# A change to a kernel

A Trainium2 kernel in Tile for eight cores. Each change is traced through the code before it is run; then its result is given, and at the end why.

## The inputs

From the reference program:

~~~python
D_MODEL = 1024
BATCH = 1
SEQ = 1024
DEPTH = 2
GRID_W = 64
CTX_LEN = 256
EPS = 1e-6
ROPE_BASE = 10000.0
CONV_CH = 256
CONV_K = 31
RET_HEADS = 4
RET_DK = 64
RET_DV = 64
RET_CHUNK = 64
MLA_HEADS = 8
MLA_Q_RANK = 256
MLA_KV_RANK = 128
MLA_NOPE = 64
MLA_ROPE = 32
MLA_V = 64
D_MIX = CONV_CH + RET_HEADS * RET_DV + MLA_HEADS * MLA_V
PROJ_SIZES = (2 * CONV_CH, RET_HEADS * RET_DK, RET_HEADS * RET_DK, RET_HEADS * RET_DV, RET_HEADS * RET_DV,
              MLA_Q_RANK, MLA_KV_RANK, MLA_ROPE)
D_IN = 2 * CONV_CH + 2 * RET_HEADS * RET_DK + 2 * RET_HEADS * RET_DV + MLA_Q_RANK + MLA_KV_RANK + MLA_ROPE
D_FF = ((8 * D_MODEL // 3 + 255) // 256) * 256
ATTN_BLOCK = 128
kernel_name = "hybrid_conv_retention_mla_dit_block"
_drawn_inputs = setup_float32
def setup_float32(seed: int = 0) -> dict:
    key = jax.random.key(0)
    ks = iter(jax.random.split(key, 32))
    L = DEPTH
    def nrm(shape, scale):
        return jax.random.normal(next(ks), shape, jnp.float32) * scale
    def gain(n):
        return 1.0 + nrm((L, n), 0.02)
    base = jnp.log1p(-jnp.power(2.0, -5.0 - jnp.arange(RET_HEADS, dtype=jnp.float32)))
    return {
        "x": nrm((BATCH, SEQ, D_MODEL), 1.0),
        "c": nrm((BATCH, D_MODEL), 1.0),
        "ctx": nrm((BATCH, CTX_LEN, D_MODEL), 1.0),
        "c_ctx": nrm((D_MODEL,), 1.0),
        "mod_w": nrm((L, D_MODEL, 6 * D_MODEL), 0.5 * D_MODEL ** -0.5),
        "mod_b": nrm((L, 6 * D_MODEL), 0.02),
        "pre1_g": gain(D_MODEL),
        "post1_g": gain(D_MODEL),
        "pre2_g": gain(D_MODEL),
        "post2_g": gain(D_MODEL),
        "w_in": nrm((L, D_MODEL, D_IN), D_MODEL ** -0.5),
        "conv_w": nrm((L, CONV_K, CONV_CH), CONV_K ** -0.5),
        "conv_b": nrm((L, CONV_CH), 0.02),
        "conv_ln_g": gain(CONV_CH),
        "conv_ln_b": nrm((L, CONV_CH), 0.02),
        "ret_log_decay": base[None, None, :] * jnp.exp(nrm((L, 2, RET_HEADS), 0.1)),
        "ret_gn_g": gain(RET_HEADS * RET_DV),
        "mla_q_norm_g": gain(MLA_Q_RANK),
        "mla_w_uq": nrm((L, MLA_Q_RANK, MLA_HEADS * (MLA_NOPE + MLA_ROPE)), MLA_Q_RANK ** -0.5),
        "mla_kv_norm_g": gain(MLA_KV_RANK),
        "mla_w_ukv": nrm((L, MLA_KV_RANK, MLA_HEADS * (MLA_NOPE + MLA_V)), MLA_KV_RANK ** -0.5),
        "w_out": nrm((L, D_MIX, D_MODEL), D_MIX ** -0.5),
        "ffn_w_in": nrm((L, D_MODEL, 2 * D_FF), D_MODEL ** -0.5),
        "ffn_w_out": nrm((L, D_FF, D_MODEL), D_FF ** -0.5),
    }
def setup_float32(seed=0):
    import zlib
    import numpy as np
    out = dict(_drawn_inputs(seed))
    spreads = {}
    factors = {'pre1_g': 4.381,
     'post1_g': 6.546,
     'pre2_g': 5.027,
     'post2_g': 6.865,
     'conv_b': 5.706,
     'conv_ln_g': 35.566,
     'conv_ln_b': 36.165,
     'ret_gn_g': 8.0,
     'mla_q_norm_g': 8.0,
     'mla_kv_norm_g': 8.0}
    for name, (base, spread) in spreads.items():
        noise = np.random.default_rng([zlib.crc32(name.encode()), seed]).standard_normal(out[name].shape)
        drawn = base * np.exp(spread * noise) if base else spread * noise
        out[name] = __import__('jax').numpy.asarray(drawn.astype(out[name].dtype))
    for name, factor in factors.items():
        out[name] = (out[name] * factor).astype(out[name].dtype)
    return out
def setup_inputs():
    return {k: jnp.asarray(v).astype(jnp.bfloat16) for k, v in setup_float32(0).items()}
~~~

## The kernel

This version passes the check below. Parts that the changes do not touch are left out, as marked.

~~~python
import numpy as np
import concourse.bass as bass
import concourse.tile as tile
from concourse import mybir
F32 = mybir.dt.float32
F16 = mybir.dt.float16
BF = mybir.dt.bfloat16
ALU = mybir.AluOpType
ACT = mybir.ActivationFunctionType
AX = mybir.AxisListType
PSUM = bass.MemoryType.PSUM
RG = [list(range(8))]
EIGHT = ("core_a", "core_b", "hbm")
D = 1024
NT = 160
NL = 128
FF = 2816
EPS = 1e-6
MW = 8 * 128 + 2 * NT
SHW = 5 * 128 + 2 * NT + 3
def input_shard_spec():
    return {
        "x": (None, EIGHT, None),
        "ctx": (None, EIGHT, None),
        "c": (None, EIGHT),
        "c_ctx": (EIGHT,),
        "mod_w": (None, EIGHT, None),
    }
def _tables():
    per_core = []
    for r in range(8):
# ... lines 32 to 34 left out
        def rope_tab(width, parts):
            f = width // 4
            inv = 10000.0 ** (-np.arange(f) / f)
            cs, sn = np.ones((128, NT)), np.zeros((128, NT))
            for p in range(128):
                d = p % width
                pos = row if d < width // 2 else col
                ang = pos * inv[d % f]
# ... lines 43 to 59 left out
        cols += [np.broadcast_to(np.concatenate(v)[None], (128, 24)) for v in (df, db, mf, mb)]
        per_core.append(np.concatenate([np.broadcast_to(c, (128, c.shape[1])) for c in cols], axis=1))
# ... lines 62 to 77 left out
    shared = np.concatenate([ident, rot(64), rot(32), np.maximum(t - s, 0), np.maximum(s - t, 0),
                             np.broadcast_to(tl + 1, (128, NT)), np.broadcast_to(tr, (128, NT)),
                             127 - s, s, 31 - s], axis=1).astype(np.float16)
    return core, shared
def kernel(tc, ins, outs):
    nc = tc.nc
    V, S, G, T, Q = nc.vector, nc.scalar, nc.gpsimd, nc.tensor, nc.sync
# ... lines 85 to 92 left out
    with es:
        P = lambda name, bufs=1, **k: es.enter_context(tc.tile_pool(name=name, bufs=bufs, **k))
        cst = P("cst")
        ring = P("ring", 12)
        wk = P("wk", 2)
# ... lines 98 to 101 left out
        def mmt(name="mm"):
            return ps.tile([128, 512], F32, tag="mm", name=name)
        def stt_(name="st"):
            return pst.tile([128, 512], F32, tag="st", name=name)
        def acct(name="acc"):
            return pacc.tile([128, 512], F32, tag="acc", name=name)
        SYNC = mybir.DependencyInfo(mybir.DependencyClass.Sync, mybir.DependencyReason.DATA)
        def after(dma, gate):
            if gate is not None:
                tc.add_manual_dep(dma.ins, gate.ins.name, SYNC, reason="load after the exchange")
        def chunk(src, nk, n, gate=None, w=None):
            if w is None:
                w = ring.tile([128, 2048], BF, tag="w", name="w")
            wv = w[:, 0:nk * n].rearrange("p (k n) -> p k n", k=nk)
            after(Q.dma_start(wv, src.rearrange("(k p) n -> p k n", p=128)), gate)
# ... lines 117 to 134 stand in the diff
        dplus, dminus = sh[:, 384:512], sh[:, 512:640]
        tokf, tokb = sh[:, 640:800], sh[:, 800:960]
        scol = sh[:, 960:963]
        warm = cst.tile([128, 2], F32, name="warm")
        V.memset(warm[:], 0.0)
        S.activation(warm[:], warm[:], ACT.Tanh)
        PNAMES = (("pre1_g", 8), ("post1_g", 8), ("pre2_g", 8), ("post2_g", 8), ("conv_b", 2), ("conv_ln_g", 2),
                  ("conv_ln_b", 2), ("ret_gn_g", 2), ("mla_q_norm_g", 2), ("mla_kv_norm_g", 1))
        pa0 = cst.tile([64, 128], BF, name="pa0")
        Q.dma_start(pa0[0:48, :], ins["mod_b"][0, :].rearrange("(b p) -> b p", p=128))
        Q.dma_start(pa0[48:64, :], ins["pre1_g"][:, :].rearrange("l (b p) -> (l b) p", p=128))
        pa = cst.tile([70, 128], BF, name="pa")
        pb = cst.tile([48, 128], BF, name="pb")
        pc = cst.tile([124, 128], BF, name="pc")
        lgb = cst.tile([128, 16], BF, name="lgb")
        off = {"pre1_g": (0, 8)}
        def load_params():
            row = 0
            for n, nb in PNAMES[1:]:
                Q.dma_start(pa[row:row + 2 * nb, :], ins[n][:, :].rearrange("l (b p) -> (l b) p", p=128))
                off[n] = (16 + row, nb)
                row += 2 * nb
        ct = cst.tile([128, FC], F16, name="ct")
        RC, RS = ct[:, 0:160], ct[:, 160:320]
        MC, MS = ct[:, 320:480], ct[:, 480:640]
        hm = ct[:, 640:656]
        cdist = ct[:, 656:704].rearrange("p (d n) -> p d n", d=2)
        cmask = ct[:, 704:752].rearrange("p (d n) -> p d n", d=2)
        identb = cst.tile([128, 128], BF, name="identb")
        V.tensor_copy(identb[:], ident)
# ... lines 165 to 171 stand in the diff
        V.memset(mhalf[:], -0.5)
        PK = cst.tile([128, 1088], F16, name="PK")
        PVS = cst.tile([128, 1040], F16, name="PVS")
        PV = PVS[:, 0:528].rearrange("p (h e) -> p h e", h=8)
        GS = PVS[:, 528:1040].rearrange("p (s d b e) -> p s d b e", s=2, d=2, b=2)
        junk = cst.tile([1, 4], F16, name="junk")
        KEc = cst.tile([128, 4, 256], F16, name="KEc")
        KOc = cst.tile([128, 4, 256], F16, name="KOc")
# ... lines 180 to 184 left out
        for ke, ko in ((PKE, PKO), (KEc, KOc)):
            G.memset(ke[96:128, :, :], 1.0)
            G.memset(ko[0:32, :, :], 0.0)
            G.memset(ko[0:1, :, :], 1.0)
        G.memset(QO[0:32, :, :], 0.0)
        G.memset(PV[:, :, 64:66], 1.0)
        G.memset(VVc[:, :, :, 64:66], 1.0)
        onesm = cst.tile([128, 128], F16, name="onesm")
        V.memset(onesm[:], 1.0 / 256)
        sc = cst.tile([128, 2], F32, name="sc")
        S.activation(sc[:], c2[:], ACT.Tanh, scale=0.5)
        sc1 = cst.tile([128, 2], F32, name="sc1")
        V.scalar_tensor_tensor(sc1[:], sc[:], 1.0, c2[:], ALU.add, ALU.mult)
        scv = cst.tile([128, 2], F16, name="scv")
        V.tensor_scalar(scv[:], sc1[:], 0.5, None, ALU.mult)
        MOD = cst.tile([128, 2, 48, 2], F32, name="MOD")
        def mod_part(l, g, dst):
# ... lines 202 to 216 stand in the diff
            T.transpose(tp[:, 128 * b:128 * (b + 1)], xin[:, 128 * b:128 * (b + 1)], identb[:])
        for b in range(0, 8, 2):
# ... lines 219 to 225 stand in the diff
        CW = cst.tile([128, 124], F32, name="CW")
        def tr_to(dst, src, n):
            t = ps.tile([128, 1024], BF, tag="mm", name="tp")
            T.transpose(t[:, 0:n], src[0:n, :], identb[0:n, 0:n])
            V.tensor_copy(dst, t[:, 0:n])
        t = ps.tile([128, 1024], BF, tag="mm", name="tp")
        T.transpose(t[:, 0:64], pa0[:, :], identb[0:64, 0:64])
        V.tensor_copy(MB[:, 0:48], t[:, 0:48])
        V.tensor_copy(PT[:, 0:16], t[:, 48:64])
# ... lines 235 to 241 stand in the diff
        def scaled(n, l, f, name):
            o = cst.tile([128, off[n][1]], F32, name=name)
            V.tensor_scalar(o[:], par(n, l), f, None, ALU.mult)
            return o
        def coef_a(l, gname, blk, name):
            o = cst.tile([128, 8, 2], F32, name=name)
            V.tensor_scalar(o[:], MOD[:, l, blk:blk + 8, :], 1.0, None, ALU.add)
            V.tensor_tensor(o[:], o[:], par(gname, l).unsqueeze(2).broadcast_to([128, 8, 2]), ALU.mult)
            return o
        def coef_g(l, gname, blk, name):
            o = cst.tile([128, 8, 2], F32, name=name)
            V.tensor_tensor(o[:], MOD[:, l, blk:blk + 8, :], par(gname, l).unsqueeze(2).broadcast_to([128, 8, 2]), ALU.mult)
# ... lines 254 to 256 left out
        def load_uqkv(l):
            wq_ = ring.tile([128, 2048], BF, tag="w", name="w")
            wq = wq_[:, 0:1536].rearrange("p (k n) -> p k n", k=2)
            Q.dma_start(wq, ins["mla_w_uq"][l].rearrange("(k p) n -> p k n", p=128))
            wkv_ = ring.tile([128, 2048], BF, tag="w", name="w")
            wkv = wkv_[:, 0:1024].rearrange("p (h e) -> p h e", h=8)
            Q.dma_start(wkv, ins["mla_w_ukv"][l].rearrange("p (h e) -> p h e", h=8))
            return wq, wkv
        def arrange(wq, wkv, krc):
            krw = wk.tile([128, 8, 4, 32], BF, tag="krw", name="krw", bufs=1)
            V.tensor_copy(krw[:], krc[:, :, 128:160].unsqueeze(2).broadcast_to([128, 8, 4, 32]))
            wk2 = wk.tile([128, 8, 64], BF, tag="wk2", name="wk2", bufs=1)
            wq2 = wk.tile([128, 2, 768], BF, tag="wuq2", name="wuq2", bufs=1)
# ... lines 270 to 277 left out
        def load_win(l, gate=None):
            out = {}
            for i, (a, b) in enumerate(win_order):
                if a < 0:
                    out[a] = load_uqkv(l)
                else:
                    out[a] = chunk(ins["w_in"][l, :, a:b], 8, b - a, gate=gate if i == 1 else None)
                if i == 0 and l == 0:
                    Q.dma_start(ct[:], core_tab[bass.ds(pid, 1), :, :].rearrange("o p f -> (o p) f"))
                    Q.dma_start(lgb[:], ins["ret_log_decay"][:, :, :].rearrange("l d h -> (l d h)").rearrange("(o n) -> o n", o=1).broadcast_to([128, 16]))
                    Q.dma_start(pc[:], ins["conv_w"][:, :, :].rearrange("l k (b p) -> (l k b) p", p=128))
                    load_params()
                    Q.dma_start(pb[:], ins["mod_b"][1, :].rearrange("(b p) -> b p", p=128))
            return out
        mp1 = cst.tile([128, 160], F32, name="mp1")
        mg1 = wk.tile([128, 8, 160], F32, tag="yp", name="mg1", bufs=1)
        def load_rest(gate):
            for i, (l, g) in enumerate(((0, 1), (0, 2), (1, 0), (1, 1), (1, 2))):
                load_mod(l, g, gate if i == 0 else None)
        def mod_send():
            for i, (l, g) in enumerate(((0, 1), (0, 2), (1, 0), (1, 1), (1, 2))):
                mod_part(l, g, mp1[:, 32 * i:32 * (i + 1)])
            gather(mg1[:], mp1[:])
        def mod_recv():
            V.reduce_sum(MOD[:, 0, 16:48, :], mg1[:, :, 0:64].rearrange("p r (b v) -> p b v r", v=2), axis=AX.X)
            V.reduce_sum(MOD[:, 1, :, :], mg1[:, :, 64:160].rearrange("p r (b v) -> p b v r", v=2), axis=AX.X)
            V.tensor_tensor(MOD[:, 0, 16:48, :], MOD[:, 0, 16:48, :], MB[:, 16:48].unsqueeze(2).broadcast_to([128, 32, 2]), ALU.add)
            V.tensor_tensor(MOD[:, 1, :, :], MOD[:, 1, :, :], MB[:, 48:96].unsqueeze(2).broadcast_to([128, 48, 2]), ALU.add)
        def build_decay(l):
            Mk = wk.tile([128, 4, 128], F16, tag="Mk", name="Mk", bufs=1)
            for h in range(4):
                e = wk.tile([128, 128], F32, tag="mke", name="mke")
                V.tensor_scalar(e[:], dminus, lg[:, l * 8 + 4 + h:l * 8 + 5 + h], None, ALU.mult)
                V.scalar_tensor_tensor(e[:], dplus, lg[:, l * 8 + h:l * 8 + h + 1], e[:], ALU.mult, ALU.add)
# ... lines 312 to 314 left out
            for d in range(2):
                for b in range(2):
                    S.activation(XI[:, d, b, :], (tokf, tokb)[d], ACT.Exp, scale=lgp[:, l, d, b:b + 1])
                    cv = co[:, :, :, d, b].rearrange("p n c -> p (n c)")
                    S.activation(cv, cdist[:, d, :], ACT.Exp, scale=lgp[:, l, d, b:b + 1])
                    V.tensor_tensor(cv, cv, cmask[:, d, :], ALU.mult)
            ze = wk.tile([128, 4, 4], F32, tag="ze", name="ze", bufs=1)
            for i, (d, c) in enumerate(((0, 0), (1, 1), (0, 2), (1, 1))):
                np_ = 128 if i < 2 else 32
                S.activation(ze[0:np_, i, :], lg[0:np_, l * 8 + 4 * d:l * 8 + 4 * d + 4], ACT.Exp, scale=scol32[0:np_, c:c + 1])
            return Mk, XI, co, ze
        def build_diag(l, mid=None):
            dg = one.tile([128, 31, 2, 128], F16, tag="dg", name="dg")
            for k in range(31):
                for b in range(2):
                    i = (l * 31 + k) * 2 + b
                    e = V if (2 * k + b) % (3 - l) == 0 else G
# ... lines 332 to 335 left out
        def sums(acc, sq, b, nb, width, n):
            T.matmul(acc[:, 0:1], sq[:, 0:128], inv[n][:], start=(b == 0), stop=(b == nb - 1 and width == 128))
            if width > 128:
                T.matmul(acc[:, 1:2], sq[:, 32:160], inv[n][:], start=False, stop=(b == nb - 1))
        def rstd(acc, width, name, eps=EPS):
            ne = 2 if width > 128 else 1
            v = wk.tile([128, 2], F32, tag="rv", name=name)
            V.tensor_scalar(v[:, 0:ne], acc[:, 0:ne], eps, None, ALU.add)
            r = wk.tile([128, 2], F32, tag="rr", name=name)
            G.tensor_tensor(r[:, 0:ne], v[:, 0:ne], mhalf[:, 0:ne], ALU.pow)
            dgr = wk.tile([128, NT], F16, tag="dgr", name=name)
            V.tensor_scalar(dgr[:, 0:128], ident, r[:, 0:1], None, ALU.mult)
            if width > 128:
                V.tensor_scalar(dgr[:, 128:160], ident[:, 96:128], r[:, 1:2], None, ALU.mult)
            bt = stt_()
# ... lines 351 to 364 stand in the diff
            V.tensor_tensor(t[:, 0:width], xT[:, b, 0:width], r[:, 0:width], ALU.mult)
            for v, (c0, c1) in enumerate(SEG):
                if c1 > width:
                    continue
                if on_v:
# ... lines 370 to 381 stand in the diff
                T.matmul(out, w[:, k, c0:c0 + m], h[:, k, 0:width], start=(k == 0), stop=(k == 7))
        def gemm_k(groups, h, width):
            for k in range(8):
                for outs_ in groups:
# ... lines 386 to 405 stand in the diff
            if width > 128:
                V.tensor_scalar(dgr[:, 128:160], ident[:, 96:128], r[:, 1:2], None, ALU.mult)
            bt = stt_()
            T.matmul(bt[:, 0:width], ones[:], dgr[:, 0:width], start=True, stop=True)
            return bt
        def residual_mod(yp, acc, width, eps, A, l, shblk):
            ne = 2 if width > 128 else 1
            v = wk.tile([128, 2], F32, tag="rv", name="ry")
# ... lines 414 to 429 stand in the diff
                e.tensor_tensor(yp[:, b, 0:width], yp[:, b, 0:width], rr[:, 0:width], ALU.mult)
                e.tensor_tensor(xT[:, b, 0:width], xT[:, b, 0:width], yp[:, b, 0:width], ALU.add)
            for b in (0, 1):
                upd(V, rb, b)
            rx = spread(r2, width, "rx")
            h = wk.tile([128, 8, NT], F16, tag="h", name="h", bufs=1)
            for b in range(8):
                if b in (3, 5, 7):
                    upd(G, rs, b)
                elif b > 1:
                    upd(V, rb, b)
                apply_mod(h, b, rx, A, l, shblk, width, b in (3, 7))
            return h
        win = load_win(0, mgate)
        wprep = arrange(*win[-1], win[1792])
        h = modulated(A1[0], 0, 0, NT)
        hops = dict(lastop)
        def behind_h():
            st = contextlib.ExitStack()
            st.enter_context(tc.issue_after(hops["V"].ins))
            st.enter_context(tc.issue_after(hops["S"].ins))
# ... lines 451 to 453 left out
        G.memset(sL[:], 0.0)
        G.memset(sC[:], 0.0)
# ... lines 456 to 468 left out
        for l in range(2):
# ... lines 470 to 485 left out
            two = lambda q: q[:, 0:320].rearrange("p (b t) -> p b t", b=2)
            t, tcq_ = mmt(), mmt()
            tv, tcq = two(t), two(tcq_)
            for k in range(8):
                for out, w_, c0, wd, i in ((tv[:, 0], w, 0, NT, 0), (tv[:, 1], krwv, 0, NT, 1), (tcq[:, 0, 0:W], win[1536], 0, W, 0), (tcq[:, 1, 0:W], win[1536], 128, W, 1)):
                    T.matmul(out, w_[:, k, c0:c0 + 128], h[:, k, 0:wd], start=(k == 0 and i == 0), stop=(k == 7 and i == 1))
            sq = wk.tile([128, NT], BF, tag="sq", name="sq", bufs=3)
            S.activation(sq[:], tv[:, 0], ACT.Square)
            acc = acct()
            sums(acc, sq, 0, 1, NT, 128)
            accq = acct()
            for b in range(2):
                sq = wk.tile([128, NT], BF, tag="sq", name="sq", bufs=3)
                S.activation(sq[:, 0:W], tcq[:, b, 0:W], ACT.Square)
                sums(accq, sq, b, 2, W, 256)
# ... lines 501 to 505 left out
            r = rstd(acc, NT, "rckv")
            rq_ = rstd(accq, W, "rcq")
# ... lines 508 to 512 left out
            S.copy(krr[:], tv[:, 1])
            t3 = acct()
            T.matmul(t3[:, 0:NT], rot32, krr[:], start=True, stop=True)
            ckf = wk.tile([128, NT], F32, tag="ckf", name="ckf", bufs=1)
            V.tensor_scalar(ckf[:], tv[:, 0], kvg[:, 0:1], None, ALU.mult)
            ckn = wk.tile([128, NT], F16, tag="ckn", name="ckn", bufs=1)
            V.tensor_tensor(ckn[:], ckf[:], r[:, 0:NT], ALU.mult)
            V.tensor_tensor(cqn[:, :, 0:W], cqf[:, :, 0:W], rq_[:, 0:W].unsqueeze(1).broadcast_to([128, 2, W]), ALU.mult)
            tau, tag_ = mmt(), mmt()
            tuv, tgv = two(tau), two(tag_)
# ... lines 523 to 525 left out
            S.activation(th[:, :, 0:W], tgv[:, :, 0:W], ACT.Tanh, scale=0.5)
            YP = wk.tile([128, 2, 220], F16, tag="YP", name="YP", bufs=1)
            V.scalar_tensor_tensor(YP[:, :, 15:143], th[:, :, 0:128], 1.0, tuv[:, :, 0:128], ALU.add, ALU.mult)
            ev = GE[:].rearrange("p (s g b t) -> p s g b t", s=2, g=2, b=2)
            if not last:
                V.scalar_tensor_tensor(YP[:, :, 173:205], th[:, :, 128:160], 1.0, tuv[:, :, 128:160], ALU.add, ALU.mult)
# ... lines 532 to 538 left out
            t4 = acct()
            for j in range(4):
                T.matmul(t4[:, 128 * j:128 * j + 128], wk2[:, 2 * j:2 * j + 2, :], ckn[:, 0:128], start=True, stop=True)
            t5 = acct()
# ... lines 543 to 548 left out
            V.tensor_tensor(kro[:], ta[:], tb[:], ALU.add)
            V.tensor_copy(PKE[64:96], kro[64:96, 0:128].unsqueeze(1).broadcast_to([32, 4, 128]))
            V.tensor_copy(PKO[32:64], kro[32:64, 0:128].unsqueeze(1).broadcast_to([32, 4, 128]))
# ... lines 552 to 559 left out
            if l == 0:
                with behind_h():
                    V.tensor_copy(hm32[:], hm)
                for i in range(16):
                    G.tensor_scalar(HL[:, i, :], ident, hm32[:, i:i + 1], 1.0, ALU.mult, ALU.mult)
            S.copy(PV[:, :, 0:64], t5[:].rearrange("p (h e) -> p h e", h=8))
            scl = 96.0 ** -0.5
            for half in range(2):
                t = mmt()
                tv = t[:, 0:320].rearrange("p (b t) -> p b t", b=2)
                for i in range(2):
                    j = 2 * half + i
                    for k in range(2):
                        T.matmul(tv[:, i, 0:W], wuq[:, k, 128 * j:128 * j + 128], cqn[:, k, 0:W], start=(k == 0), stop=(k == 1))
                S.activation(QE[0:64, 2 * half:2 * half + 2, 0:W], tv[0:64, :, 0:W], ACT.Copy, scale=scl)
                S.activation(QO[64:128, 2 * half:2 * half + 2, 0:W], tv[64:128, :, 0:W], ACT.Copy, scale=scl)
            t = mmt()
            tv = t[:, 0:320].rearrange("p (b t) -> p b t", b=2)
            for i in range(2):
                for k in range(2):
                    T.matmul(tv[:, i, 0:W], wuq[:, k, 512 + 128 * i:640 + 128 * i], cqn[:, k, 0:W], start=(k == 0), stop=(k == 1))
            raw = wk.tile([128, 2, NT], F16, tag="raw", name="raw", bufs=1)
            S.activation(raw[:, :, 0:W], tv[:, :, 0:W], ACT.Copy, scale=scl)
            t = mmt()
            tv = t[:, 0:320].rearrange("p (b t) -> p b t", b=2)
            T.matmul(tv[:, :, 0:W], rot32, raw[:, :, 0:W], start=True, stop=True)
            ra = wk.tile([128, 2, NT], F16, tag="ra", name="ra", bufs=1)
            V.tensor_tensor(ra[:, :, 0:W], raw[:, :, 0:W], MC[:, 0:W].unsqueeze(1).broadcast_to([128, 2, W]), ALU.mult)
            rb = wk.tile([128, 2, NT], F16, tag="rb", name="rb", bufs=1)
            V.tensor_tensor(rb[:, :, 0:W], tv[:, :, 0:W], MS[:, 0:W].unsqueeze(1).broadcast_to([128, 2, W]), ALU.mult)
            rq = wk.tile([128, 2, NT], F16, tag="rq", name="rq", bufs=1)
            V.tensor_tensor(rq[:, :, 0:W], ra[:, :, 0:W], rb[:, :, 0:W], ALU.add)
# ... lines 592 to 595 left out
            def rope64(src, dst, scale, width):
                raw = wk.tile([128, 2, NT], F16, tag="raw", name="raw", bufs=1)
                S.activation(raw[:, :, 0:width], src, ACT.Copy, scale=scale)
                tr = mmt()
# ... lines 600 to 602 left out
                V.tensor_tensor(a[:, :, 0:width], raw[:, :, 0:width], RC[:, 0:width].unsqueeze(1).broadcast_to([128, 2, width]), ALU.mult)
                b = wk.tile([128, 2, NT], F16, tag="rb", name="rb", bufs=1)
                V.tensor_tensor(b[:, :, 0:width], trv[:, :, 0:width], RS[:, 0:width].unsqueeze(1).broadcast_to([128, 2, width]), ALU.mult)
                V.tensor_tensor(dst, a[:, :, 0:width], b[:, :, 0:width], ALU.add)
            tkk, tvv = mmt(), mmt()
            tkv, tvw = two(tkk), two(tvv)
# ... lines 609 to 618 left out
            tt = ps.tile([128, 1024], F16, tag="mm", name="tp")
# ... lines 620 to 629 left out
            for d in range(2):
                V.tensor_tensor(kz[:, d, :].rearrange("p (h e) -> p h e", h=4), tt[:, 256:512].rearrange("p (h e) -> p h e", h=4),
                                ze[:, d, :].unsqueeze(2).broadcast_to([128, 4, 64]), ALU.mult)
                V.tensor_tensor(kzc[:, d, :].rearrange("p (h e) -> p h e", h=4), tt[0:32, 768:1024].rearrange("p (h e) -> p h e", h=4),
                                ze[0:32, 2 + d, :].unsqueeze(2).broadcast_to([32, 4, 64]), ALU.mult)
            for src, (kk, v_) in enumerate(((kz, vt), (kzc, vc))):
                t = mmt()
# ... lines 637 to 645 left out
            def gate_x3():
                gates.append(G.tensor_copy(junk[0:1, 0:1], RVS[0:1, 7, 0:1]))
# ... lines 648 to 653 left out
            mix = wk.tile([128, 8, NT], F16, tag="mix", name="mix", bufs=1)
            if l == 0:
                load_rest(sgate)
            wout = [chunk(ins["w_out"][l, :, 256 * i:256 * (i + 1)], 8, 256, gate=sgate if l == 1 and i == 0 else None) for i in range(4)]
            prod = []
            for n in range(2 if last else 3):
                pr = wk.tile([128, 8, 4, 64], F16, tag="pr", name="pr", bufs=3)
                src = 0 if n == 0 else 1
                G.tensor_tensor(pr[:], RVS[:, :, 528 + 256 * src:784 + 256 * src].rearrange("p c (q e) -> p c q e", q=4),
                                     co[:, n].rearrange("p c d b -> p c (d b)").unsqueeze(3).broadcast_to([128, 8, 4, 64]), ALU.mult)
# ... lines 664 to 669 left out
            def halo():
                t = mmt()
# ... lines 672 to 732 left out
            def probs_a(par_, j):
                Kc, QT, kr0, row0, kr1, o0 = SIDE[par_]
                Pt = wk.tile([128, MW], F16, tag="Pt", name="Pt")
                pv = Pt[:, 1024:1344].rearrange("p (b t) -> p b t", b=2)
                t = stt_()
                tv = t[:, 0:320].rearrange("p (b t) -> p b t", b=2)
# ... lines 739 to 750 left out
            def mix_v(par_, j, Pt, pv):
# ... lines 752 to 755 left out
                if not last:
                    av = accc[32 * par_:32 * par_ + 32, 0:264].rearrange("p (j e) -> p j e", j=4)
                    for kb in (8, 9):
                        T.matmul(av[:, j, 0:65], pv[:, kb - 8, 128:160], VVc[:, kb - 8, hh, 0:65], start=(kb == 8 and j == 0), stop=(kb == 9 and j == 3), tile_position=(0, 32 * par_))
                for kb in range(8):
                    T.matmul(accv[:, j, 0:65], Pt[:, 128 * kb:128 * kb + 128], RVS[:, kb, 66 * hh:66 * hh + 65], start=False, stop=(kb == 7 and j == 3))
            def finish(a, np0, np_, dst, par_):
# ... lines 763 to 765 left out
                V.tensor_tensor(dst, accv[:, :, 0:64], rc[np0:np0 + np_].broadcast_to([np_, 4, 64]), ALU.mult)
            max_head(0, 0, (0, 1))
            ctx_k(0)
            V.tensor_copy(KEc[64:96].rearrange("p j (r t) -> p j r t", r=8), RK[64:96, :, 1056:1088].unsqueeze(1).broadcast_to([32, 4, 8, 32]))
            ctx_k(1)
            V.tensor_copy(KOc[32:64].rearrange("p j (r t) -> p j r t", r=8), RK[32:64, :, 1056:1088].unsqueeze(1).broadcast_to([32, 4, 8, 32]))
            halo()
            max_head(0, 1, (0, 1))
            tq_ = mmt()
            tqv = two(tq_)
# ... lines 776 to 791 left out
            V.tensor_tensor(a_[:, :, 0:W], qraw[:, :, 0:W], RC[:, 0:W].unsqueeze(1).broadcast_to([128, 2, W]), ALU.mult)
            trq = mmt()
            trv = two(trq)
            T.matmul(trv[:, :, 0:W], rot64, qraw[:, :, 0:W], start=True, stop=True)
            b_ = wk.tile([128, 2, NT], F16, tag="rb", name="rb", bufs=1)
            V.tensor_tensor(b_[:, :, 0:W], trv[:, :, 0:W], RS[:, 0:W].unsqueeze(1).broadcast_to([128, 2, W]), ALU.mult)
# ... lines 798 to 800 left out
            def gate_gemm():
                gt_.append(two(mmt()))
                for b in range(2):
                    gemm8(gt_[0][:, b, 0:W], win[1280], 128 * b, 128, h, W)
            def gate_act():
                S.activation(thg[:, :, 0:W], gt_[0][:, :, 0:W], ACT.Tanh, scale=0.5)
                V.scalar_tensor_tensor(sg[:, :, 0:W], thg[:, :, 0:W], 1.0, gt_[0][:, :, 0:W], ALU.add, ALU.mult)
            def q_rot():
                V.tensor_tensor(qT[:, :, 0:W], a_[:, :, 0:W], b_[:, :, 0:W], ALU.add)
                for d in range(2):
                    V.tensor_tensor(qx[:, d, :, 0:W], qT[:, :, 0:W], XI[:, d, :, 0:W], ALU.mult)
            def ret_scores():
                Sr = wk.tile([128, 4, 128], F16, tag="Sr", name="Sr", bufs=1)
                for i in range(2):
                    t = mmt()
# ... lines 816 to 819 left out
                if not last:
                    Src = wk.tile([32, 4, 32], F16, tag="Src", name="Src", bufs=1)
                    for i in range(2):
                        t = mmt()
# ... lines 824 to 830 left out
            def conv_some(n):
                if not conv_t:
                    conv_t.append(mmt())
                cv = two(conv_t[0])
# ... lines 835 to 840 left out
            def conv_bias():
                cv = two(conv_t[0])
                for b in range(2):
                    V.tensor_scalar(cd[:, b, 0:W], cv[:, b, 0:W], par("conv_b", l)[:, b:b + 1], None, ALU.add)
                    G.tensor_copy(cdh[:, b, 0:W], cd[:, b, 0:W])
            def conv_mean():
                acc = mmt()
                for b in range(2):
                    T.matmul(acc[:, 0:W], onesm[:], cdh[:, b, 0:W], start=(b == 0), stop=(b == 1))
                sqs = []
                for b in range(2):
                    V.tensor_tensor(cd[:, b, 0:W], cd[:, b, 0:W], acc[:, 0:W], ALU.subtract)
                    sq = wk.tile([128, NT], BF, tag="sq", name="sq", bufs=3)
                    S.activation(sq[:, 0:W], cd[:, b, 0:W], ACT.Square)
                    sqs.append(sq)
                return sqs
            def conv_z(b, r):
# ... lines 858 to 860 left out
                S.activation(th[:, 0:W], zt[:, 0:W], ACT.Tanh, scale=0.5, bias=lnb05[:, b:b + 1])
                return zt, th
            def conv_fin(b, zz):
                zt, th = zz
                V.tensor_scalar(zt[:, 0:W], zt[:, 0:W], 0.5, lnb05[:, b:b + 1], ALU.mult, ALU.add)
                V.scalar_tensor_tensor(mix[:, b, 0:W], th[:, 0:W], 1.0, zt[:, 0:W], ALU.add, ALU.mult)
            def state(idx, dst):
                t = mmt()
                n_ = 0
                for i in idx:
                    for c in range(8):
                        T.matmul(t[:, 0:256], ident, prod[i][:, c].rearrange("p q e -> p (q e)"), start=(n_ == 0), stop=(n_ == 8 * len(idx) - 1))
                        n_ += 1
                tq = t[:, 0:256].rearrange("p (d b e) -> p d b e", d=2, b=2)
                V.tensor_copy(dst[0:64, :, :, 0, :], tq[0:64])
                V.tensor_copy(dst[64:128, :, :, 1, :], tq[64:128])
            def ret_out(o_, np_, Ss, v_, c0, st_):
# ... lines 878 to 883 left out
                for n_, (o1, l1, r1) in enumerate(ops):
                    T.matmul(o1, l1, r1, start=(n_ == 0), stop=(n_ == 7))
            def gn_a(a, np_):
                av = a[0:np_, 0:256].rearrange("p (h e) -> p h e", h=4)
                mu = wk.tile([128, 4, 1], F32, tag="mu", name="mu")
                V.reduce_sum(mu[0:np_], av, axis=AX.X)
                V.tensor_scalar(mu[0:np_], mu[0:np_], 1.0 / 64, None, ALU.mult)
                d = wk.tile([128, 4, 64], F32, tag="gd", name="gd")
                V.tensor_tensor(d[0:np_], av, mu[0:np_].broadcast_to([np_, 4, 64]), ALU.subtract)
                d2 = wk.tile([128, 4, 64], F32, tag="gd2", name="gd2")
                S.activation(d2[0:np_], d[0:np_], ACT.Square)
                return d, d2
            def gn_b(d, d2, np_):
                vr = wk.tile([128, 4, 1], F32, tag="vr", name="vr")
                V.reduce_sum(vr[0:np_], d2[0:np_], axis=AX.X)
                V.tensor_scalar(vr[0:np_], vr[0:np_], 1.0 / 64, EPS, ALU.mult, ALU.add)
                vq = wk.tile([128, 4, 1], F32, tag="vq", name="vq")
                G.tensor_tensor(vq[0:np_], vr[0:np_], mhalf[0:np_, :].unsqueeze(2), ALU.pow)
                return vq
            def gn_c(d, vr, np_):
                yr = wk.tile([128, 4, 64], F16, tag="yr", name="yr")
                V.tensor_tensor(yr[0:np_], d[0:np_], vr[0:np_].broadcast_to([np_, 4, 64]), ALU.mult)
# ... lines 906 to 913 left out
            for i, (par_, js) in enumerate(steps):
                for n, j in enumerate(js):
# ... lines 916 to 933 left out
                    Pt, pv = probs_a(par_, j)
# ... lines 935 to 940 left out
                    if i == 3 and n == 1:
                        ro = acct("ro")
                        ret_out(ro[:, 0:256], 128, Sr, vt, 0, sL)
                        g0 = gn_a(ro, 128)
                        if not last:
                            roc = mmt("roc")
# ... lines 947 to 955 left out
                    probs_b(par_, j, Pt, 1)
                    pend = (par_, j, Pt, pv)
                    if i == 3 and n == 0:
                        cacc = mmt()
                        for b in range(2):
                            sums(cacc, sqs[b], b, 2, W, 256)
                        if l == 0:
                            mod_recv()
                    if i == 3 and n == 1:
                        r = rstd(cacc, W, "rln")
# ... lines 966 to 984 left out
            tt = ps.tile([128, 1024], F16, tag="mm", name="tp")
            ttv = tt[:, 0:640].rearrange("p (b t) -> p b t", b=4)
            for b in range(4):
                T.transpose(ttv[:, b, 0:128], att[:, 2 * b:2 * b + 2, :].rearrange("p h e -> p (h e)"), ident)
                if not last:
                    for p_ in range(2):
                        T.transpose(ttv[64 * p_:64 * p_ + 64, b, 128:160], attc[32 * p_:32 * p_ + 32, b, :], ident[32 * p_:32 * p_ + 32, 32 * p_:32 * p_ + 32], tile_position=(32 * p_, 64 * p_))
            S.copy(mix[:, 4:8, 0:W], ttv[:, :, 0:W])
            conv_fin(1, zts[1])
            tt = ps.tile([128, 1024], F16, tag="mm", name="tp")
# ... lines 995 to 999 left out
            for b in range(2):
                V.scalar_tensor_tensor(mix[:, 2 + b, 0:W], ttv[:, b, 0:W], gn05[:, b:b + 1], sg[:, b, 0:W], ALU.mult, ALU.mult)
            if l == 0:
                GP1 = {0: coef_g(0, "post1_g", 16, "GP1_0")}
            mla.close()
            if l == 0:
                GP1[1] = coef_g(1, "post1_g", 16, "GP1_1")
                A2 = {0: coef_a(0, "pre2_g", 32, "A2_0"), 1: coef_a(1, "pre2_g", 32, "A2_1")}
                GP2 = {0: coef_g(0, "post2_g", 40, "GP2_0"), 1: coef_g(1, "post2_g", 40, "GP2_1")}
                A1[1] = coef_a(1, "pre1_g", 8, "A1_1")
# ... lines 1010 to 1023 stand in the diff
            spare = []
            def load_ahead():
                if last:
                    spare.append(one.tile([128, 3, 2048], BF, tag="dg", name="sp1"))
                    t_ = one.tile([128, 4, 2048], BF, tag="RVS", name="sp2")
                    for n in range(7):
                        d_ = spare[0][:, n] if n < 3 else t_[:, n - 3]
                        ahead.append(chunk(ins["ffn_w_out"][1, 256 * n:256 * (n + 1), :], 2, 1024, w=d_))
                else:
                    t_ = one.tile([128, 4, 2048], BF, tag="RVS", name="sp2")
                    for n, (k0, k1, i) in enumerate(((0, 8, 0), (8, 16, 0), (16, 22, 0), (0, 8, 1))):
                        ahead.append(chunk(ins["ffn_w_out"][0, 128 * k0:128 * k1, 256 * i:256 * (i + 1)], k1 - k0, 256, w=t_[:, n]))
            for c in range(11):
                if c == (4 if last else 3):
                    load_ahead()
                wu = chunk(ins["ffn_w_in"][l, :, 256 * c:256 * (c + 1)], 8, 256)
                wg = chunk(ins["ffn_w_in"][l, :, FF + 256 * c:FF + 256 * (c + 1)], 8, 256)
                for m in range(2):
                    t = mmt()
                    tv = t[:, 0:320].rearrange("p (b t) -> p b t", b=2)
                    gemm8(tv[:, 1, 0:W], wg, 128 * m, 128, h, W)
                    gemm8(tv[:, 0, 0:W], wu, 128 * m, 128, h, W)
                    s_ = wk.tile([128, NT], F32, tag="silu", name="silu", bufs=3)
                    fS = S.activation(s_[:, 0:W], tv[:, 1, 0:W], ACT.Tanh, scale=0.5)
                    s2 = wk.tile([128, NT], F32, tag="silu2", name="silu2", bufs=3)
                    V.scalar_tensor_tensor(s2[:, 0:W], s_[:, 0:W], 1.0, tv[:, 1, 0:W], ALU.add, ALU.mult)
                    fV = V.tensor_tensor(hid[:, 2 * c + m, 0:W], tv[:, 0, 0:W], s2[:, 0:W], ALU.mult)
# ... lines 1051 to 1058 left out
            yp = wk.tile([128, 8, NT], F32, tag="yp", name="yp", bufs=1)
            acc = acct()
            for i in range(4):
                ws = [ahead.pop(0) if ahead else chunk(ins["ffn_w_out"][l, 128 * k0:128 * k1, 256 * i:256 * (i + 1)], k1 - k0, 256) for k0, k1 in ((0, 8), (8, 16), (16, 22))]
                for m in range(2):
                    t = mmt()
                    for k in range(22):
                        T.matmul(t[:, 0:W], ws[k // 8][:, k % 8, 128 * m:128 * m + 128], hid[:, k, 0:W], start=(k == 0), stop=(k == 21))
                    post(t[:, 0:W], 2 * i + m, GP2[l], yp, acc, W)
            win = load_win(1)
            h = residual_mod(yp, acc, W, 4 * EPS, A1[1], 1, 0)
        GD = wk.tile([128, 8, 128], F16, tag="Pt", name="GD")
# ... lines 1071 to 1073 left out
        GPb = wk.tile([128, 1024], F32, tag="yp", name="GPb", bufs=1)
        identf = cst.tile([128, 128], F32, name="identf")
        V.tensor_copy(identf[:], ident)
        for hf in range(2):
            t = acct()
            for i in range(4):
                T.transpose(t[:, 128 * i:128 * i + 128], xT[:, 4 * hf + i, 0:128], identf[:])
            S.copy(xtok[:, 512 * hf:512 * hf + 512], t[:])
            t = acct()
            T.matmul(t[:], ones[:], GD[:, 4 * hf:4 * hf + 4, :], start=True, stop=True)
            S.copy(GPb[:, 512 * hf:512 * hf + 512], t[:])
        yt = [mmt(), mmt()]
        for c in range(11):
            w = ahead.pop(0) if ahead else chunk(ins["ffn_w_out"][1, 256 * c:256 * (c + 1), :], 2, 1024)
# ... lines 1088 to 1092 left out
        fo = wk.tile([128, 1024], BF, tag="Pt", name="fo")
        for hf in range(2):
            scr = wk.tile([128, 512], BF, tag="cqf", name="scr", bufs=1)
            S.activation(scr[:], yt[hf][:], ACT.Square, accum_out=ss[:, hf:hf + 1])
        sv = wk.tile([128, 2], F32, tag="rv", name="sv")
        V.tensor_tensor(sv[:, 0:1], ss[:, 0:1], ss[:, 1:2], ALU.add)
        V.tensor_scalar(sv[:, 0:1], sv[:, 0:1], 1.0 / D, 4 * EPS, ALU.mult, ALU.add)
        sr = wk.tile([128, 2], F32, tag="rr", name="sr")
        G.tensor_tensor(sr[:, 0:1], sv[:, 0:1], mhalf[:, 0:1], ALU.pow)
        for hf in range(2):
# ... lines 1103 to 1105 left out
            (V if hf else G).tensor_tensor(fo[:, cs], o_[:], xtok[:, cs], ALU.add)
        fas = [one.tile([128, 8, 512], BF, tag=("RK", "RVS")[hf], name=f"fa{hf}") for hf in range(2)]
# ... lines 1108 to 1112 left out
        for hf, cs in enumerate(halves):
            fa = fas[hf]
            Q.dma_start(outs[0][0].rearrange("(r p) n -> p r n", p=128)[:, :, cs], fa[:])
~~~

## The check

Each version is built for the chip and then run in the instruction-level simulator with its race detector on. The run must end, and the outputs must be finite and agree with the reference within bounds. A version can fail by a data race, a semaphore race, a deadlock, NaN or inf, wrong values, a read of memory that it has not written, or a refusal by the build. The simulator fills memory that was never written with NaN and refuses most reads of bytes that still belong to an earlier tile. Tile gives a tile its slot at its first write; tiles of one tag take their slots in the order in which the code first writes them, while other ready work may be reordered; a deadlock over slots is found when the kernel is built. The race detector takes semaphore waits and drains, with what follows from them, as order. Queue order serves between TensorE's matmuls and transposes, except in the row-tile case below; on another engine it does not order a compute instruction's write after an earlier compute instruction's read, whatever the distance. It also counts as data races, when nothing orders them, two engines on one PSUM bank and 32-partition quadrant, reads included; two matmuls from different row tiles of one tiling mode into one bank and quadrant; and two Pool instructions in which different Q7 cores both read or both write the same 16 partitions, the cores being counted from each operand's start partition. A wait on an engine's compute instruction covers its earlier compute instructions. Most reads of SBUF or PSUM bytes last written under another tensor's name are refused, padding included.

## Change 1, to the kernel above

~~~diff
--- before.py
+++ after.py
@@ -117,18 +117,18 @@
             return wv
         es.enter_context(tc.manual_schedule(engines={ET.Pool, ET.SP}))
         c2 = cst.tile([128, 2], BF, name="c2")
-        Q.dma_start(c2[:, 0:1], ins["c"][0, :].rearrange("(p o) -> p o", o=1))
-        Q.dma_start(c2[:, 1:2], ins["c_ctx"][:].rearrange("(p o) -> p o", o=1))
         mw = {}
         def load_mod(l, g, gate=None):
             w = ring.tile([128, 2048], BF, tag="w", name="w")
             after(Q.dma_start(w[:], ins["mod_w"][l, :, 2048 * g:2048 * (g + 1)]), gate)
             mw[l, g] = w
+        load_mod(0, 0)
+        Q.dma_start(c2[:, 0:1], ins["c"][0, :].rearrange("(p o) -> p o", o=1))
+        Q.dma_start(c2[:, 1:2], ins["c_ctx"][:].rearrange("(p o) -> p o", o=1))
         xin = wk.tile([128, 1024], BF, tag="Pt", name="xin")
         Q.dma_start(xin[:], ins["x"][0])
-        cin = wk.tile([32, 1024], BF, tag="Pt", name="cin")
-        Q.dma_start(cin[:], ins["ctx"][0])
-        load_mod(0, 0)
+        cin = wk.tile([128, 1024], BF, tag="Pt", name="cin")
+        Q.dma_start(cin[96:128, :], ins["ctx"][0])
         sh = cst.tile([128, SHW], F16, name="sh")
         S.dma_start(sh[:], shared_tab[:, :])
         ident, rot64, rot32 = sh[:, 0:128], sh[:, 128:256], sh[:, 256:384]
@@ -165,7 +165,7 @@
         ones = cst.tile([128, 128], F16, name="ones")
         V.memset(ones[:], 1.0)
         inv = {}
-        for n_ in (1024, 128, 256):
+        for n_ in (1024, 512, 128, 256):
             inv[n_] = cst.tile([128, 1], BF, name=f"inv{n_}")
             V.memset(inv[n_][:], 1.0 / n_)
         mhalf = cst.tile([128, 4], F32, name="mhalf")
@@ -202,15 +202,21 @@
             t = mmt()
             for b in range(16):
                 T.matmul(t[:, 2 * b:2 * b + 2], mw[l, g][:, 128 * b:128 * (b + 1)], scv[:], start=True, stop=True)
-            V.tensor_copy(dst, t[:, 0:32])
+            return V.tensor_copy(dst, t[:, 0:32])
         def gather(dst, src):
             with tc.collective(replica_groups=RG, shared_outs=[dst], sems=1) as cc:
                 inc = cc.remote_dma_broadcast_einops(dst, src, remote_sem=cc.sems[0], repeat="R p f -> S p R f")
                 cc.wait_inc(cc.sems[0], inc, acquire=[dst])
         mp0 = cst.tile([128, 32], F32, name="mp0")
         mg0 = cst.tile([128, 8, 32], F32, name="mg0")
-        mod_part(0, 0, mp0[:])
+        mgate = mod_part(0, 0, mp0[:])
         gather(mg0[:], mp0[:])
+        MX2 = cst.tile([128, 2], F32, name="MX2")
+        V.memset(MX2[:], 1.0)
+        junk2 = wk.tile([128, 1024], BF, tag="yp", name="junk2", bufs=1)
+        S.activation(junk2[:], xin[:], ACT.Square, accum_out=MX2[:, 0:1])
+        S.activation(junk2[96:128, :], cin[96:128, :], ACT.Square, accum_out=MX2[96:128, 1:2])
+        V.tensor_scalar(MX2[:], MX2[:], 1.0 / D, None, ALU.mult)
         xT = one.tile([128, 8, NT], F32, name="xT")
         tp = ps.tile([128, 1024], BF, tag="mm", name="tp")
         for b in range(8):
@@ -219,7 +225,7 @@
             V.tensor_copy(xT[:, b:b + 2, 0:128], tp[:, 128 * b:128 * b + 256].rearrange("p (b t) -> p b t", b=2))
         tp = ps.tile([128, 1024], BF, tag="mm", name="tp")
         for b in range(8):
-            T.transpose(tp[:, 32 * b:32 * (b + 1)], cin[:, 128 * b:128 * (b + 1)], identb[0:32, 0:32])
+            T.transpose(tp[:, 32 * b:32 * (b + 1)], cin[96:128, 128 * b:128 * (b + 1)], identb[96:128, 96:128], tile_position=(96, 0))
         V.tensor_copy(xT[:, :, 128:160], tp[:, 0:256].rearrange("p (b t) -> p b t", b=8))
         PT = cst.tile([128, 86], F32, name="PT")
         MB = cst.tile([128, 96], F32, name="MB")
@@ -235,7 +241,7 @@
         def par(n, l):
             r0, nb = off[n]
             return PT[:, r0 + l * nb:r0 + (l + 1) * nb]
-        mgate = V.reduce_sum(MOD[:, 0, 0:16, :], mg0[:].rearrange("p r (b v) -> p b v r", v=2), axis=AX.X)
+        V.reduce_sum(MOD[:, 0, 0:16, :], mg0[:].rearrange("p r (b v) -> p b v r", v=2), axis=AX.X)
         V.tensor_tensor(MOD[:, 0, 0:16, :], MOD[:, 0, 0:16, :], MB[:, 0:16].unsqueeze(2).broadcast_to([128, 16, 2]), ALU.add)
         lgp = cst.tile([128, 2, 2, 2], F32, name="lgp")
         lg = cst.tile([128, 16], F32, name="lg")
@@ -351,14 +357,6 @@
             T.matmul(bt[:, 0:width], ones[:], dgr[:, 0:width], start=True, stop=True)
             return bt
         SEG = ((0, 128), (128, 160))
-        def sumsq_x(width):
-            acc = acct()
-            for b in range(8):
-                sq = wk.tile([128, NT], BF, tag="sq", name="sq", bufs=3)
-                S.activation(sq[:, 0:width], xT[:, b, 0:width], ACT.Square)
-                sums(acc, sq, b, 8, width, 1024)
-            V.tensor_copy(MX2[:], acc[:, 0:2])
-            return rstd(acc, width, "rx")
         lastop = {}
         def apply_mod(h, b, r, A, l, shblk, width, on_v):
             t = wk.tile([128, NT], F16, tag="ht", name="ht", bufs=3)
@@ -370,12 +368,20 @@
                     lastop["V"] = V.tensor_scalar(h[:, b, c0:c1], t[:, c0:c1], A[:, b, v:v + 1], MOD[:, l, shblk + b, v:v + 1], ALU.mult, ALU.add)
                 else:
                     lastop["S"] = S.activation(h[:, b, c0:c1], t[:, c0:c1], ACT.Identity, scale=A[:, b, v:v + 1], bias=MOD[:, l, shblk + b, v:v + 1])
-        MX2 = cst.tile([128, 2], F32, name="MX2")
         def modulated(A, l, shblk, width):
-            r = sumsq_x(width)
+            r = rstd(MX2, width, "rx")
             h = wk.tile([128, 8, NT], F16, tag="h", name="h", bufs=1)
+            hc = wk.tile([128, 8, 32], F32, tag="gd", name="hc")
+            V.tensor_tensor(hc[:], xT[:, :, 128:160], r[:, 128:160].unsqueeze(1).broadcast_to([128, 8, 32]), ALU.mult)
+            G.tensor_tensor(hc[:], hc[:], A[:, :, 1:2].broadcast_to([128, 8, 32]), ALU.mult)
+            G.tensor_tensor(h[:, :, 128:160], hc[:], MOD[:, l, shblk:shblk + 8, 1:2].broadcast_to([128, 8, 32]), ALU.add)
             for b in range(8):
-                apply_mod(h, b, r, A, l, shblk, width, b % 2)
+                t = wk.tile([128, NT], F16, tag="ht", name="ht", bufs=3)
+                V.tensor_tensor(t[:, 0:128], xT[:, b, 0:128], r[:, 0:128], ALU.mult)
+                if b in (2, 4, 6):
+                    lastop["V"] = V.tensor_scalar(h[:, b, 0:128], t[:, 0:128], A[:, b, 0:1], MOD[:, l, shblk + b, 0:1], ALU.mult, ALU.add)
+                else:
+                    lastop["S"] = S.activation(h[:, b, 0:128], t[:, 0:128], ACT.Identity, scale=A[:, b, 0:1], bias=MOD[:, l, shblk + b, 0:1])
             return h
         def gemm8(out, w, c0, m, h, width):
             for k in range(8):
@@ -386,20 +392,21 @@
                     for i, (out, w, c0) in enumerate(outs_):
                         T.matmul(out, w[:, k, c0:c0 + 128], h[:, k, 0:width], start=(k == 0 and i == 0), stop=(k == 7 and i == len(outs_) - 1))
         def post(psum_blk, b, GP, yp, acc, width):
-            sq = wk.tile([128, NT], BF, tag="sq", name="sq", bufs=3)
-            S.activation(sq[:, 0:width], psum_blk, ACT.Square)
             for v, (c0, c1) in enumerate(SEG):
                 if c1 > width:
                     continue
                 V.tensor_scalar(yp[:, b, c0:c1], psum_blk[:, c0:c1], GP[:, b, v:v + 1], None, ALU.mult)
+            sq = wk.tile([128, NT], BF, tag="sq", name="sq", bufs=3)
+            S.activation(sq[:, 0:width], psum_blk, ACT.Square)
             xy = wk.tile([128, NT], BF, tag="xy", name="xy")
-            G.tensor_tensor(xy[:, 0:width], xT[:, b, 0:width], yp[:, b, 0:width], ALU.mult)
+            (V if b > 5 else G).tensor_tensor(xy[:, 0:width], xT[:, b, 0:width], yp[:, b, 0:width], ALU.mult)
             pp = wk.tile([128, NT], BF, tag="pp", name="pp")
             S.activation(pp[:, 0:width], yp[:, b, 0:width], ACT.Square)
             for i, q in enumerate((sq, xy, pp)):
-                T.matmul(acc[:, 2 * i:2 * i + 1], q[:, 0:128], inv[1024][:], start=(b == 0 and i == 0), stop=(b == 7 and i == 2 and width == 128))
+                ic = inv[512 if i == 1 else 1024]
+                T.matmul(acc[:, 2 * i:2 * i + 1], q[:, 0:128], ic[:], start=(b == 0 and i == 0), stop=(b == 7 and i == 2 and width == 128))
                 if width > 128:
-                    T.matmul(acc[:, 2 * i + 1:2 * i + 2], q[:, 32:160], inv[1024][:], start=False, stop=(b == 7 and i == 2))
+                    T.matmul(acc[:, 2 * i + 1:2 * i + 2], q[:, 32:160], ic[:], start=False, stop=(b == 7 and i == 2))
         def spread(r, width, name):
             dgr = wk.tile([128, NT], F16, tag="dgr", name=name)
             V.tensor_scalar(dgr[:, 0:128], ident, r[:, 0:1], None, ALU.mult)
@@ -414,16 +421,18 @@
             V.tensor_scalar(v[:, 0:ne], acc[:, 0:ne], eps, None, ALU.add)
             r = wk.tile([128, 2], F32, tag="rr", name="ry")
             G.tensor_tensor(r[:, 0:ne], v[:, 0:ne], mhalf[:, 0:ne], ALU.pow)
-            a = wk.tile([128, 2], F32, tag="ra1", name="ra1")
-            V.tensor_tensor(a[:, 0:ne], acc[:, 4:4 + ne], r[:, 0:ne], ALU.mult)
-            V.scalar_tensor_tensor(a[:, 0:ne], acc[:, 2:2 + ne], 2.0, a[:, 0:ne], ALU.mult, ALU.add)
-            rb = spread(r, width, "ry")
-            V.tensor_tensor(a[:, 0:ne], a[:, 0:ne], r[:, 0:ne], ALU.mult)
-            V.tensor_tensor(MX2[:, 0:ne], MX2[:, 0:ne], a[:, 0:ne], ALU.add)
+            st3 = wk.tile([128, 4], F32, tag="ra1", name="ra1")
+            V.tensor_copy(st3[:, 0:4:3 - ne], acc[:, 2:6:3 - ne])
+            a = wk.tile([128, 2], F32, tag="ra2", name="ra2")
+            for c in range(ne):
+                V.scalar_tensor_tensor(a[:, c:c + 1], st3[:, 2 + c:3 + c], r[:, c:c + 1], st3[:, c:c + 1], ALU.mult, ALU.add)
+            for c in range(ne):
+                V.scalar_tensor_tensor(MX2[:, c:c + 1], a[:, c:c + 1], r[:, c:c + 1], MX2[:, c:c + 1], ALU.mult, ALU.add)
             v2 = wk.tile([128, 2], F32, tag="rv2", name="rv2")
             V.tensor_scalar(v2[:, 0:ne], MX2[:, 0:ne], 0.0, EPS, ALU.max, ALU.add)
             r2 = wk.tile([128, 2], F32, tag="rr2", name="rr2")
             G.tensor_tensor(r2[:, 0:ne], v2[:, 0:ne], mhalf[:, 0:ne], ALU.pow)
+            rb = spread(r, width, "ry")
             rs = wk.tile([128, NT], F32, tag="rs", name="rs", bufs=1)
             S.copy(rs[:, 0:width], rb[:, 0:width])
             def upd(e, rr, b):
@@ -1010,14 +1019,13 @@
             yp = wk.tile([128, 8, NT], F32, tag="yp", name="yp", bufs=1)
             acc = acct()
             for i in range(4):
-                t = mmt()
-                tv = two(t)
+                tm = [mmt(), mmt()]
                 for k0 in (0, 4):
                     for m in range(2):
                         for k in range(k0, k0 + 4):
-                            T.matmul(tv[:, m, 0:W], wout[i][:, k, 128 * m:128 * m + 128], mix[:, k, 0:W], start=(k == 0 and m == 0), stop=(k == 7 and m == 1))
+                            T.matmul(tm[m][:, 0:W], wout[i][:, k, 128 * m:128 * m + 128], mix[:, k, 0:W], start=(k == 0), stop=(k == 7))
                 for m in range(2):
-                    post(tv[:, m, 0:W], 2 * i + m, GP1[l], yp, acc, W)
+                    post(tm[m][:, 0:W], 2 * i + m, GP1[l], yp, acc, W)
             h = residual_mod(yp, acc, W, EPS, A2[l], l, 24)
             hid = one.tile([128, 22, NT], F16, tag="RK", name="hid")
             ahead = []
~~~

### Trace

1. Hunks in order.
 - Loads: `load_mod(0, 0)` moves ahead of the two `c2` DMAs. `cin` becomes [128,1024] with only rows 96:128 loaded (tag Pt).
 - `inv` gains key 512.
 - `mod_part` returns its copy, and `mgate` becomes that copy.
 - New `MX2` statistics: two ScalarE Squares with `accum_out`, and `junk2` on tag yp.
 - The `cin` transposes move to row tile 96.
 - `mgate = V.reduce_sum` loses its name.
 - `sumsq_x` goes, with its acc bank and copy into `MX2`.
 - `modulated` is rewritten with `hc` (tag gd) on Pool.
 - `post` is reordered; xy uses 1/512, and goes to VectorE for b>5.
 - `residual_mod` gets `st3`, tag ra2, and a later `spread`.
 - The w_out loop uses two mm banks, `tm`.

2. Loads. SP is manually scheduled, so its order is mod_w(0,0), c, c_ctx, x, ctx. `load_mod` uses `ring`, `after` and `mw`, all defined above it. `mod_part(0,0)` reads `mw[0,0]` and `scv`, which derives from c2. None of these loads waits on a gate. Nothing is read sooner than loaded.

3. Who reads `cin` rows 0:96? The readers are `S.activation(junk2[96:128, :], cin[96:128, :], ...)` and `T.transpose(..., cin[96:128, ...], identb[96:128, 96:128], tile_position=(96, 0))`. Both stay within rows 96:128, so the unwritten rows are untouched. xin and cin take the two Pt slots. The next Pt tile (`probs_a`) comes much later.

4. Transpose legality. K is 32 rows at start 96, so row tile 96 agrees with the operands' start. The output covers 128 partitions from 0, so the column is 0. identb's diagonal block at 96 is a 32x32 identity. The output is 32 bf16 columns at 64-byte steps, an even aligned run. The TensorE page wants the tile position to match the operands' start partitions, at 0/32/64/96, and it does. All eight transposes share one row tile. Any previous occupant of the bank is released by VectorE copies. No cross-row-tile conflict arises.

5. Does `MX2` hold what `acc` held? Column 0 formerly held, on partition p, the mean square of token p. xin has token p on partition p, so the row sum of squares times 1/1024 is the same quantity, from the bf16 data that xT copies. Column 1 used `sq[:,32:160]`, so ctx token i sat on partition 96+i; cin at 96+i matches. Partitions 0:96 of column 1 hold 1.0/1024 from the memset: finite. `dgr[:, 128:160]` multiplies `ident[:, 96:128]`, whose rows below 96 are zero, so those values contribute 0.

6. Does `accum_out` overwrite or add to its destination? If it added to the 1.0, the mean would shift by 1/1024 on a quantity near 1, about 0.05% of the rstd. Either reading stays small. The accumulator destination is F32, and a bf16 data output with `accum_out` also appears in `scr`.

7. `junk2` on yp, bufs=1. It is 2048 B per partition against mg1's 8*160*4 = 5120 B, so the tag does not grow. It is written twice by ScalarE and never read. mg1's first write is the later gather, which other cores send. Can a peer write into junk2's slot early? mg1 is declared in `shared_outs=[dst]`, and the collective has ready signals that peers wait for. mod_send also follows the first layer's projections in the printed structure. The exact line calling it is left out, but the slot release precedes the ready signal.

8. Order on MX2: VectorE memset, two ScalarE accumulator writes, VectorE scale, then `rstd(MX2, ...)`. These are tracked accesses on one tile, so Tile places the waits. `MX2` is now defined before every user.

9. `mgate`. `load_win(0, mgate)` puts a Sync edge from `V.tensor_copy(dst, t[:, 0:32])` to the second window chunk. That copy needs mod_w(0,0), c2 and TensorE only; the mod_w and c2 loads are issued earlier on SP. Could the chunk block something the copy needs? No: everything needed precedes it on SP. The gate is looser than before, and carries no data dependence; the ring slots still have their own waits.

10. `modulated`. `r` is the PSUM `bt`. `V.tensor_tensor(hc[:], xT[:, :, 128:160], r[...])` has one PSUM input, which is legal. The two Pool operations use hc, A, MOD and h, all SBUF, so Pool never touches PSUM. Shapes are [128,8,32] throughout, with `A[:, :, 1:2]` and `MOD[..., 1:2]` selecting v=1, the ctx segment. Pool reads of hc after its own in-place write stay on the same partitions from start 0, and are tracked. hc is 8*32*4 = 1024 B, equal to gd's 4*64*4.

11. The b loop. b=0: t columns 0:128 are written, then ScalarE writes h. b=4: VectorE. b=7: ScalarE. Columns 128:160 of t are never read here. h is complete: eight blocks of 128 from the loop, and 32 each from Pool. `lastop["V"]` (b=6) and `lastop["S"]` (b=7) both exist for `hops`. Pool's order puts the pow in `rstd` before the hc operations, and the MOD reduction waits on the earlier gather, so no cycle forms.

12. `sumsq_x` removed. Its waits were only those around acc and sq. Its only printed caller was `modulated`.

13. `post`. yp is written before xy and pp read it. psum_blk is read by VectorE and ScalarE in one bank, but Tile serialises same-bank pairs. For b=6 and 7 xy is VectorE on SBUF operands, legal. The matmul group: start at b=0,i=0 only, on column 0; columns 1 to 5 find cleared bits and overwrite. The last stop is b=7,i=2.

14. `residual_mod` with ne=2: the step is 1, so st3[0:4] = acc[2:6], that is xy0, xy1, pp0, pp1. For ne=1 the step is 2: st3[0], st3[2] = acc[2], acc[4], the written columns; st3[1] and st3[3] stay unread. Then a = pp*r + xy, where xy carries 2/1024, and MX2 = a*r + MX2. This equals the old 2*xy*r + pp*r². For rows 0:96 of column 1 the sum may go negative, but `ALU.max` with 0.0 and EPS caps the pow near 1000, and ident zeroes it. No NaN enters.

15. `spread` for rb now follows r2's pow. It needs only r, and rb is still produced before `rs` and `upd`. Two st tiles (rb, rx) live together, as they did in the removed order. No slot wait closes on itself.

16. `tm`: two mm tiles open at once. `t, tcq_` and `yt` already hold two open mm tiles, so the tag has at least two slots. For i=0, m=0 runs k 0..3, m=1 runs 0..3, then both run 4..7. Each bank has its own start at k=0 and stop at k=7. For i=1 the m=1 write waits on `post` readers, which do not need i=1. i=3 covers blocks 6 and 7. The mm transposes before are drained into mix by ScalarE and VectorE ahead of these matmuls.

17. Space growth is `inv512` and ra2: under a hundred bytes. No total can be formed, and none is needed.

18. Weighing: no fault was found. The riskiest access is the ctx block moved to partitions 96:128. It is closed by `identb[96:128, 96:128], tile_position=(96, 0)` together with the `ident[:, 96:128]` selection in `rstd`. The next riskiest is `junk2` on yp, closed by mg1's `shared_outs`. The forecast is a pass.

Verdict before the run: it passes the check (chance of passing: 86 in 100).

### Result

The version passed the check.

## Why change 1 passed

A near version read memory that it had not written, or went out of bounds:

~~~text
concourse.bass_interp.WorkerFailure: Worker process crashed during simulation: 1 (exit code 1), 2 (exit code 1), 3 (exit code 1), 4 (exit code 1), 5 (exit code 1), 6 (exit code 1), 7 (exit code 1), 8 (exit code 1)
Worker 1 raised RuntimeError: Attempt to read data for psum tensor acc_3813 (id: 253) accessed memory that's potentially conflicting with
- av0_3244 (line 107, id: 181)
(The other workers' errors are in this exception's `raised`, and on stderr.)
~~~

From that version to this one:

~~~diff
--- before.py
+++ after.py
@@ -423,5 +423,5 @@
             G.tensor_tensor(r[:, 0:ne], v[:, 0:ne], mhalf[:, 0:ne], ALU.pow)
             st3 = wk.tile([128, 4], F32, tag="ra1", name="ra1")
-            V.tensor_copy(st3[:], acc[:, 2:6])
+            V.tensor_copy(st3[:, 0:4:3 - ne], acc[:, 2:6:3 - ne])
             a = wk.tile([128, 2], F32, tag="ra2", name="ra2")
             for c in range(ne):
~~~

The place most easily broken is the copy out of `acc` in `residual_mod`. `post` writes `acc[:, 2 * i + 1:2 * i + 2]` only under `if width > 128`. At width 128 (`ne` = 1) only columns 0, 2 and 4 are written, so 3 and 5 still hold whatever an earlier tile left in that bank.

The near version copied `acc[:, 2:6]` whatever the width. At `ne` = 1 that takes in columns 3 and 5. The message names a read of `acc_3813` that conflicts with `av0_3244`. It does not name the instruction, but this copy is the only line that differs from the version that passed; that it is the second layer's copy is inferred, the definition of `W` being left out.

The passing line `V.tensor_copy(st3[:, 0:4:3 - ne], acc[:, 2:6:3 - ne])` has step 2 at `ne` = 1, so it reads columns 2 and 4 and writes `st3` columns 0 and 2. At `ne` = 2 the step is 1 and all four columns have been written. Of the two later loops `for c in range(ne)`, only the first reads `st3`, at columns `c` and `2 + c`, so the unwritten `st3` columns are never read.

The rule, from the check and the message: most reads of SBUF or PSUM bytes last written under another tensor's name are refused. On a chip the near copy would fetch stale values that nothing uses (not run).

The trace in hindsight. Step 14 decided it: it ran `ne` = 1 and found only `acc[2]` and `acc[4]` read, "the written columns". Step 18 ranks other accesses as riskiest.

Step 9 is false: "needs mod_w(0,0), c2 and TensorE only". `scv` also needs the ScalarE Tanh and two VectorE operations. Step 12 is false: "only those around acc and sq". The removed Squares also read `xT`, and a copy wrote `MX2`.

Step 7's "the slot release precedes the ready signal" is a guess, and the call of `mod_send` is left out. Step 6 left open whether `accum_out` adds; the pass shows only that the result stays within bounds. The pass also settles, for the simulator, the row-96 transposes and the `mgate` order.

To carry over. When a copy of several accumulator columns replaces reads sized by the width, list which columns the matmuls write at each width and check that the slice names only those.
